# A change to a kernel

A Trainium2 kernel in Tile. Each change is traced through the code before it is run; then its result is given, and at the end why.

## The inputs

From the reference program:

~~~python
D_MODEL = 1024
BATCH = 1
SEQ = 1024
DEPTH = 1
N_MEM = 256
EPS = 1e-6
HEAD_DIM = 64
DIL_PATTERNS = ((128, 1), (512, 4), (2048, 16))
N_GROUPS = len(DIL_PATTERNS)
ATTN_SLOTS = 4
ATTN_HEADS = N_GROUPS * ATTN_SLOTS
ATTN_WIDTH = ATTN_HEADS * HEAD_DIM
ATTN_OUT = ATTN_SLOTS * HEAD_DIM
ROT_DIM = HEAD_DIM // 4
ROPE_THETA = 500000.0
CONV_WIDTH = 768
CONV_K = 3
MEM_HEADS = 4
MEM_HEAD_DIM = 128
MEM_WIDTH = MEM_HEADS * MEM_HEAD_DIM
N_BRANCH = 3
IN_SIZES = (ATTN_WIDTH, ATTN_WIDTH, ATTN_WIDTH, CONV_WIDTH, CONV_WIDTH, CONV_WIDTH,
            MEM_WIDTH, N_BRANCH * D_MODEL)
IN_COLS = sum(IN_SIZES)
IN_SPLITS = tuple(int(c) for c in np.cumsum(IN_SIZES)[:-1])
N_EXPERT_GROUPS = 4
EXPERTS_PER_GROUP = 8
N_EXPERTS = N_EXPERT_GROUPS * EXPERTS_PER_GROUP
TOP_K = 2
EXPERT_FF = 512
MOE_BLOCK = 256
kernel_name = 'hybrid_dilated_conv_mem_hmoe_block'
~~~

The reference program's inputs, by name, type and shape:

~~~text
x: float32 [1, 1024, 1024]
mem: float32 [1, 256, 1024]
positions: int32 [1, 1024]
g_mix: float32 [1, 1024]
g_mem: float32 [1, 1024]
w_in: float32 [1, 1024, 8192]
g_qn_attn: float32 [1, 64]
g_kn_attn: float32 [1, 64]
w_conv: float32 [1, 3, 768]
w_mem_kv: float32 [1, 1024, 1024]
g_qn_mem: float32 [1, 128]
g_kn_mem: float32 [1, 128]
w_proj_attn: float32 [1, 256, 1024]
w_proj_conv: float32 [1, 768, 1024]
w_proj_mem: float32 [1, 512, 1024]
w_out: float32 [1, 1024, 1024]
g_ffn: float32 [1, 1024]
w_router_group: float32 [1, 1024, 4]
b_router_group: float32 [1, 4]
w_router_expert: float32 [1, 1024, 32]
b_router_expert: float32 [1, 32]
w_gate: float32 [1, 32, 1024, 512]
w_up: float32 [1, 32, 1024, 512]
w_down: float32 [1, 32, 512, 1024]
~~~

## The kernel

This version passes the check below. Parts that the changes do not touch are left out, as marked.

~~~python
import math
from fractions import Fraction
from contextlib import ExitStack
import numpy as np
import concourse.bass as bass
import concourse.tile as tile
from concourse import mybir
from concourse.masks import make_identity
from concourse._compat import with_exitstack
F32 = mybir.dt.float32
F32R = mybir.dt.float32r
BF = mybir.dt.bfloat16
# ... lines 13 to 19 left out
P = 128
S = 1024
D = 1024
NT = S // P
KT = D // P
# ... lines 25 to 27 left out
HD = 64
ROT = 16
THETA = 500000.0
DILS = (1, 4, 8)
# ... lines 32 to 39 left out
class WStream:
# ... lines 41 to 52 left out
        t = self.raw.tile([P, 512], F32, name="wraw", tag="wraw")
# ... lines 54 to 60 left out
    def _split(self):
# ... lines 62 to 67 left out
        self.nc.scalar.activation(t[:, 0, :n], r, AF.Copy)
# ... lines 69 to 90 left out
class Emit:
# ... lines 92 to 94 left out
    def later(self, n, fn):
        self.q.append((self.t + n, len(self.q), fn))
    def _due(self, all_=False):
        while True:
            for k, (t, _, fn) in enumerate(self.q):
# ... lines 100 to 107 left out
    def unit(self, fn):
        while self.a and self.a[0][0] <= self.t:
            self.a.pop(0)[1]()
        fn()
        self.t += 1
        self._due()
# ... lines 114 to 120 left out
def tile_hybrid_block(ctx, tc, x, mem, positions, g_mix, g_mem, w_in, g_qn_attn, g_kn_attn,
# ... lines 122 to 132 left out
    const = ctx.enter_context(tc.tile_pool(name="const", bufs=1))
# ... lines 134 to 136 left out
    r8 = ctx.enter_context(tc.tile_pool(name="r8", bufs=6))
    m8 = ctx.enter_context(tc.tile_pool(name="m8", bufs=2))
    mm = ctx.enter_context(tc.tile_pool(name="mm", bufs=4, space=PSUM))
    tr = ctx.enter_context(tc.tile_pool(name="tr", bufs=2, space=PSUM))
# ... lines 141 to 145 left out
    E = Emit()
# ... lines 147 to 150 left out
    def bank(name="mmb"):
        return mm.tile([P, 512], F32, name=name, tag="mm")
    def trb(name="trb"):
        return tr.tile([P, 512], F32, name=name, tag="tr")
# ... lines 155 to 157 left out
        return small.tile(shape, dt, name=name, tag=name, **({"bufs": bufs} if bufs else {}))
# ... lines 159 to 183 left out
    def mm3(ps, l, r, first, last):
        (lh, ll), (rh, rl) = l, r
        nc.tensor.matmul(ps, lhsT=lh, rhs=rh, start=first, stop=False)
        nc.tensor.matmul(ps, lhsT=lh, rhs=rl, start=False, stop=False)
        nc.tensor.matmul(ps, lhsT=ll, rhs=rh, start=False, stop=last)
    def split(hi, lo, src, g=None):
        if g is None:
            nc.scalar.activation(hi, src, AF.Copy)
            nc.vector.tensor_tensor(lo, src, hi.bitcast(F32), OP.subtract)
        else:
            nc.scalar.activation(hi, src, AF.Copy, scale=g)
            nc.vector.scalar_tensor_tensor(lo, src, g, hi.bitcast(F32), op0=OP.mult, op1=OP.subtract)
    ident = const.tile([P, P], F32, name="ident")
    make_identity(nc, ident)
    gT = const.tile([P, 2, KT], F32, name="gT")
# ... lines 199 to 201 left out
    wraw = dense.enter_context(tc.tile_pool(name="wrawp", bufs=5))
# ... lines 203 to 208 left out
    def plan_qk(g):
        W["qk", g] = []
        for kt in range(KT):
# ... lines 212 to 218 left out
            gch = [blk(w_in_k, 2 * c, 2, C_GATE + b * 1024 + cb * 256, 256) for c in range(4)]
            pch = [blk(wpk, 2 * c, 2, cb * 256, 256) for c in range(nk // 2)]
            W["proj", b].append((gch, pch))
    def plan_conv():
        W["conv"] = []
        for j in range(6):
            W["conv"].append([ws.add([3, 128], [
                (0, 384, (3, 128),
                 w_in_k[:, kt, C_CONV:C_CONV + 2304].rearrange("p (s c) -> p s c", s=3)
                 [:, :, j * 128:(j + 1) * 128])]) for kt in range(KT)])
    def plan_wide(key, wk, c0):
        W[key] = [blk(wk, kt, 1, c0, 512) for kt in range(KT)]
    w_kv_k = w_mem_kv.rearrange("(k p) c -> p k c", p=P)
    def plan_v(g):
        W["v", g] = [blk(w_in_k, 2 * c, 2, C_V + g * 256, 256) for c in range(4)]
# ... lines 234 to 243 stand in the diff
    w_pa_k = w_proj_attn.rearrange("(k p) c -> p k c", p=P)
    W["proj0"] = [blk(w_pa_k, 0, 2, cb * 256, 256) for cb in range(4)]
    plan_conv()
    plan_proj(1, w_proj_conv, 6)
    plan_wide("qm", w_in_k, C_QM)
    plan_proj(2, w_proj_mem, 4)
    w_out_k = w_out.rearrange("(k p) c -> p k c", p=P)
    for h in range(2):
        plan_wide(("out", h), w_out_k, h * 512)
    MH = 128
    msc = MH ** -0.5
    hT = [r8.tile([P, 2, S], F32R, name=f"hT{k}", tag="r8") for k in range(6)]
    hT += [m8.tile([P, 2, S], F32R, name=f"hT{k}", tag="m8") for k in range(6, 8)]
    def hcols(kt, sl):
        return hT[kt][:, 0, sl], hT[kt][:, 1, sl]
    def head_norm(pool, ps, g_tile, bufs):
# ... lines 260 to 262 left out
        nc.vector.tensor_reduce(ss, sq.rearrange("p (h d) -> p h d", d=MH), AX.X, OP.add)
        y = rsqrt(ss, 4, 1.0 / MH)
        qn = pool.tile([P, 4, MH], F32, name="mqn", tag="mqn", bufs=bufs)
        nc.vector.tensor_tensor(qn, ps.rearrange("p (h d) -> p h d", d=MH),
                                y[:, :, None].to_broadcast([P, 4, MH]), OP.mult)
        nc.gpsimd.tensor_tensor(qn, qn, g_tile[:, None, :].to_broadcast([P, 4, MH]), OP.mult)
        return qn
    xt = [a8("xt") for _ in range(4)]
    xrow = [xt[i // 2][:, i % 2] for i in range(NT)]
    for i in range(4):
        nc.sync.dma_start(xrow[i], x[i * P:(i + 1) * P])
    ws.start()
    for i in range(4, NT):
        nc.sync.dma_start(xrow[i], x[i * P:(i + 1) * P])
    xm = b8("xm")
    at = ExitStack()
    atc = at.enter_context(tc.tile_pool(name="atc", bufs=1))
    atp = at.enter_context(tc.tile_pool(name="atp", bufs=2))
    t0s = ExitStack()
    t0 = t0s.enter_context(tc.tile_pool(name="t0", bufs=1))
    junk = atp.tile([P, 512], F32, name="stg", tag="stg", bufs=1).bitcast(BF)
    def square(ss, i, r):
        nc.scalar.activation(junk, r, AF.Square, accum_out=ss[:, i:i + 1])
    ssx_ = [st([P, 4], "ssr4", bufs=2) for _ in range(2)]
    def x_square(half, i):
        square(ssx_[half], i, xrow[4 * half + i])
    def x_scale(half):
        y = rsqrt(ssx_[half], 4, 1.0 / D)
        for i in range(4):
            r = xrow[4 * half + i]
            if i % 2:
                nc.scalar.activation(r, r, AF.Copy, scale=y[:, i:i + 1])
            else:
                nc.vector.tensor_scalar(r, r, y[:, i:i + 1], None, op0=OP.mult)
    def x_piece(half, kt):
        o = slice(half * 512, (half + 1) * 512)
        p = trb() if kt % 2 else smb()
        for a in range(4):
            nc.tensor.transpose(p[:, a * P:(a + 1) * P], xrow[4 * half + a][:, kt * P:(kt + 1) * P],
                                ident)
        split(hT[kt][:, 0, o], hT[kt][:, 1, o], p, gT[:, 0, kt:kt + 1])
    cs = atc.tile([P, 2, NT, 8], F32, name="cs")
    def rope_tables():
# ... lines 306 to 315 left out
        def parts(unit, bits, n):
            c, rem = [], unit
# ... lines 318 to 328 left out
        def turns(n, a, unit):
            nc.gpsimd.tensor_scalar(n, a, float(1 / unit), MAGIC, op0=OP.mult, op1=OP.add)
# ... lines 331 to 345 left out
            nc.gpsimd.tensor_tensor(ang, ang, tt, OP.add)
        for v in CA[5:]:
            less(ang, n1, v)
        wrap(ang)
        nc.gpsimd.tensor_scalar(ang, ang, 3.1415925, -3.1415925, op0=OP.min, op1=OP.max)
        def sines():
            nc.vector.tensor_scalar(tt, ang, -1.0, None, op0=OP.mult)
            nc.vector.tensor_tensor(tt, ang, tt, OP.max)
            hp = float(np.float32(math.pi / 2))
            nc.vector.tensor_scalar(tt, tt, -1.0, hp, op0=OP.mult, op1=OP.add)
            nc.vector.tensor_scalar(tt, tt, float(math.pi / 2 - hp), None, op0=OP.add)
            nc.scalar.activation(cs[:, 1], ang, AF.Sin)
            nc.scalar.activation(cs[:, 0], tt, AF.Sin)
        return sines
    og = {}
    jp = atc.tile([P, 256], F32, name="jp")
# ... lines 362 to 368 stand in the diff
    gqk = atc.tile([P, 2, HD], F32, name="gqk")
    nc.gpsimd.dma_start(gqk[:, 0], bc_rows(g_qn_attn, HD))
    nc.gpsimd.dma_start(gqk[:, 1], bc_rows(g_kn_attn, HD))
# ... lines 372 to 377 stand in the diff
        nc.vector.tensor_scalar(maskE[64:128], jp[64:128, :128], 0.0, None, op0=OP.is_le)
        nc.gpsimd.iota(par, pattern=[[1, 128]], base=128, channel_multiplier=-1)
        nc.vector.tensor_scalar(par, par, 1, None, op0=OP.bitwise_and)
        nc.vector.tensor_scalar(mask3, par, 0.0, None, op0=OP.is_equal)
        for m_ in (maskI, maskE, mask3):
            nc.vector.tensor_scalar(m_, m_, -1.0, -NEG, op0=OP.add, op1=OP.mult)
        nc.gpsimd.dma_start(gkm, bc_rows(g_kn_mem, MH))
        for kk in range(3):
            nc.gpsimd.dma_start(wc[:, :, kk], w_conv[0, kk].rearrange("(j p) -> p j", p=P))
        nc.scalar.activation(st([P, 1], "nb1", bufs=1), ident[:, 0:1], AF.Exp)
    PVLAG = (2, 2, 2)
    qT, kT, vv, statg = {}, {}, {}, {}
    def qk_chain(g, t, ps):
        dil = DILS[g]
        sq = smb("sq")
# ... lines 393 to 396 left out
        qn = atp.tile([P, 8, HD], F32, name="qn", tag="qn", bufs=3)
        nc.vector.tensor_tensor(qn, ps.rearrange("p (h d) -> p h d", d=HD),
                                y[:, :, None].to_broadcast([P, 8, HD]), OP.mult)
        qv = qn.rearrange("p (s h) d -> p s h d", s=2)
        nc.gpsimd.tensor_tensor(qv, qv, gqk[:, :, None, :].to_broadcast([P, 2, 4, HD]), OP.mult)
        rot = qn[:, :, 0:ROT].rearrange("p h (s e) -> p h s e", s=2)
        rA = atp.tile([P, 8, 2, 8], F32, name="rA", tag="rA", bufs=1)
        rB = atp.tile([P, 8, 2, 8], F32, name="rB", tag="rB", bufs=1)
# ... lines 405 to 410 left out
        def tp():
            if t == 0:
                qT[g], kT[g] = a8("qT"), a8("kT")
            p = trb()
            qf = qn.rearrange("p h d -> p (h d)")
            for c in range(4):
                nc.tensor.transpose(p[:, c * P:(c + 1) * P], qf[:, c * P:(c + 1) * P], ident)
            n = P // dil
            L = S // dil
            for c, dst in ((0, qT[g]), (1, kT[g])):
                for pr in range(2):
                    src = p[:, (2 * c + pr) * P:(2 * c + pr + 1) * P].rearrange(
                        "p (i r) -> p r i", r=dil)
                    d = dst[:, pr].rearrange("p (r i) -> p r i", r=dil)[:, :, t * n:(t + 1) * n]
                    if c == 0:
                        nc.scalar.activation(d, src, AF.Copy)
                    else:
                        nc.vector.tensor_copy(d, src)
        lag = {NT - 2: 4, NT - 1: 6} if g == 0 else {t_: 4 for t_ in range(NT - 3, NT)}
        E.later(4 if t == 0 else lag.get(t, 3), tp)
    def qk_units(g):
        def unit(t):
            def u():
                if (g, t) == (0, 0):
                    ws.pump(2)
                    for kt in range(4):
                        x_piece(0, kt)
                        ws.pump(kt > 0)
                ps = bank()
                for kt in range(KT):
                    w = ws.get(W["qk", g][kt])
                    mm3(ps, hcols(kt, slice(t * P, (t + 1) * P)), (w[:, 0], w[:, 1]),
                        kt == 0, kt == KT - 1)
                    if t == NT - 1:
                        ws.done(W["qk", g][kt], kt % 2)
                    if (g, t) == (0, 0) and kt + 4 < KT:
                        x_piece(0, kt + 4)
                        x_square(1, kt)
                        ws.pump()
                    if g == 0 and t in (2, 3) and kt % 2:
                        x_piece(1, 4 * (t - 2) + kt // 2)
                if (g, t) == (0, 0):
                    x_scale(1)
                    sines()
                    nc.sync.dma_start(xm, mem.rearrange("(a p) d -> p a d", p=P))
                qk_chain(g, t, ps)
                ws.pump()
            return u
# ... lines 459 to 488 stand in the diff
            memT.extend([b8("memT", F32R), b8("memT", F32R)])
        p = trb()
        for b_ in range(2):
            for a in range(2):
                kt = 2 * kp + b_
                nc.tensor.transpose(p[:, (2 * b_ + a) * P:(2 * b_ + a + 1) * P],
                                    xm[:, a, kt * P:(kt + 1) * P], ident)
        for b_ in range(2):
            kt = 2 * kp + b_
            v_ = memT[kt // 4].rearrange("p s (k m) -> p s k m", k=4)
            split(v_[:, 0, kt % 4], v_[:, 1, kt % 4], p[:, b_ * 256:(b_ + 1) * 256],
                  gT[:, 1, kt:kt + 1])
        if kp == 3:
            ss = st([P, 2], "ssr2", bufs=1)
            for a in range(2):
                square(ss, a, xm[:, a])
            mrs.append(rsqrt_pool(ss, 2, 1.0 / D))
            t0s.close()
    def mem_kv(key, m_):
        def u():
            ps = bank()
            for kt in range(KT):
                w = ws.get(W[key][kt])
                v_ = memT[kt // 4].rearrange("p s (k m) -> p s k m", k=4)
                c = slice(m_ * P, (m_ + 1) * P)
                mm3(ps, (v_[:, 0, kt % 4, c], v_[:, 1, kt % 4, c]), (w[:, 0], w[:, 1]),
                    kt == 0, kt == KT - 1)
                if m_ == 1:
                    ws.done(W[key][kt], kt % 2)
            stg = atp.tile([P, 512], F32, name="stg", tag="stg", bufs=1)
            r = mrs[0][:, m_:m_ + 1]
            if key == "mv":
# ... lines 521 to 527 stand in the diff
                ss = st([P, 4], "ssm4")
                nc.vector.tensor_reduce(ss, sq, AX.X, OP.add)
                y = rsqrt_pool(ss, 4, 1.0 / MH)
                nc.gpsimd.tensor_tensor(qn, qn, y[:, :, None].to_broadcast([P, 4, MH]), OP.mult)
                nc.gpsimd.tensor_tensor(qn, qn, gkm[:, None, :].to_broadcast([P, 4, MH]), OP.mult)
                def tp():
                    stg = atp.tile([P, 512], F32, name="stg", tag="stg", bufs=1)
                    p = trb()
                    for h in range(4):
                        nc.tensor.transpose(p[:, h * P:(h + 1) * P], qn[:, h], ident)
                    nc.vector.tensor_copy(stg, p)
                    nc.gpsimd.dma_start(
                        kv_d[:, 0:D].rearrange("p (h m) -> p h m", h=4)[:, :, m_ * P:(m_ + 1) * P],
                        stg.rearrange("p (h m) -> p h m", h=4))
                E.later(6, tp)
            ws.pump()
        return u
# ... lines 545 to 548 left out
    def softmax_unit(ps, nh, nk, mask, qt, h0, g):
        pt = atp.tile([P, 512], F32, name="pt", tag="pt", bufs=4)
        sg = statg[g]
        for h in range(nh):
            c = slice(h * nk, (h + 1) * nk)
# ... lines 554 to 558 left out
        for h in range(nh):
            c = slice(h * nk, (h + 1) * nk)
# ... lines 561 to 563 left out
    def pT_of(pt):
        p = trb()
        for c in range(4):
            nc.tensor.transpose(p[:, c * P:(c + 1) * P], pt[:, c * P:(c + 1) * P], ident)
        r = atp.tile([P, 512], F32, name="pTs", tag="pTs")
        nc.scalar.activation(r, p, AF.Copy)
        return r
    def att_units(g):
        dil = DILS[g]
        L = S // dil
        units = []
        q, k = qT[g], kT[g]
        v = vv[g].rearrange("p a (t c) -> p (a t) c", c=256)
        og[g] = b8(f"og{g}")
        ov = og[g].rearrange("p a (i r) -> p a r i", r=dil)
        sel = lambda T_, h: T_[(h % 2) * 64:(h % 2 + 1) * 64, h // 2]
        def four():
            b_ = [bank(), bank()]
            return [b_[h % 2][:, (h // 2) * P:(h // 2 + 1) * P] for h in range(4)]
        def interior(r, i0, kt0, qt, pr):
            t0_ = r * L + i0
            def u():
                ps = [bank()[:, :256] for _ in range(2)]
                for h in range(2):
                    nc.tensor.matmul(ps[h],
                                     lhsT=sel(q, 2 * pr + h)[:, t0_:t0_ + P],
                                     rhs=sel(k, 2 * pr + h)[:, kt0 * P:kt0 * P + 256],
                                     start=True, stop=True)
                pt = softmax_unit(ps, 2, 256, maskI, qt, 2 * pr, g)
                def pv():
                    r_ = pT_of(pt)
                    def fin():
                        po = smb("po")
                        for h in range(2):
                            for kb in range(2):
                                c = (2 * h + kb) * P
                                nc.tensor.matmul(
                                    po[h * 64:(h + 1) * 64, :P],
                                    lhsT=v[:, kt0 + kb, (2 * pr + h) * 64:(2 * pr + h + 1) * 64],
                                    rhs=r_[:, c:c + P], start=(kb == 0), stop=(kb == 1))
                        nc.vector.tensor_copy(ov[:, pr, r, i0:i0 + P], po[:, :P])
                    E.later(1, fin)
                E.ahead(PVLAG[g], pv)
                ws.pump()
            units.append(u)
        def edge(r, kt_hi, kt_lo, qt):
            base = r * L
            def u():
                ps = four()
                for h in range(4):
                    for s, (i0, kt_) in enumerate(((L - 64, kt_hi), (0, kt_lo))):
                        nc.tensor.matmul(ps[h][s * 64:(s + 1) * 64],
                                         lhsT=sel(q, h)[:, base + i0:base + i0 + 64],
                                         rhs=sel(k, h)[:, kt_ * P:(kt_ + 1) * P],
                                         start=True, stop=True)
                pt = softmax_unit(ps, 4, P, maskE, qt, 0, g)
                def pv():
                    r_ = pT_of(pt)
                    def fin():
                        po = smb("po")
                        for h in range(4):
                            for s, kt_ in enumerate((kt_hi, kt_lo)):
                                c = (h // 2) * P + s * 64
                                nc.tensor.matmul(
                                    po[(h % 2) * 64:(h % 2 + 1) * 64, c:c + 64],
                                    lhsT=v[:, kt_, h * 64:(h + 1) * 64],
                                    rhs=r_[:, h * P + s * 64:h * P + s * 64 + 64],
                                    start=True, stop=True)
                        pv_ = po[:, :256].rearrange("p (a c) -> p a c", a=2)
                        nc.vector.tensor_copy(ov[:, :, r, L - 64:L], pv_[:, :, :64])
                        nc.vector.tensor_copy(ov[:, :, r, 0:64], pv_[:, :, 64:])
                    E.later(1, fin)
                E.ahead(PVLAG[g], pv)
                ws.pump()
            units.append(u)
        def diag(T):
            def u():
                ps = four()
                for h in range(4):
                    nc.tensor.matmul(ps[h],
                                     lhsT=sel(q, h)[:, T * P:(T + 1) * P],
                                     rhs=sel(k, h)[:, T * P:(T + 1) * P], start=True, stop=True)
                pt = softmax_unit(ps, 4, P, mask3, T, 0, g)
                def pv():
                    r_ = pT_of(pt)
                    def fin():
                        po = smb("po")
                        for h in range(4):
                            nc.tensor.matmul(
                                po[(h % 2) * 64:(h % 2 + 1) * 64, (h // 2) * P:(h // 2 + 1) * P],
                                lhsT=v[:, T, h * 64:(h + 1) * 64], rhs=r_[:, h * P:(h + 1) * P],
                                start=True, stop=True)
                        nc.vector.tensor_copy(ov[:, :, T, :],
                                              po[:, :256].rearrange("p (a i) -> p a i", a=2))
                    E.later(1, fin)
                E.ahead(PVLAG[g], pv)
                ws.pump()
# ... lines 661 to 666 left out
        elif g == 1:
# ... lines 668 to 675 left out
    def put_stats(g):
# ... lines 677 to 683 left out
        elif g == 1:
# ... lines 685 to 690 left out
    def att_group(g, before, fillers, at):
        statg[g] = st([P, NT, 2, 4], "statg", bufs=2)
        for u in qk_units(g):
            E.unit(u)
        for u in before:
            E.unit(u)
        units = att_units(g)
        for i, u in enumerate(units):
            while at and at[0] == i:
                E.unit(fillers.pop(0))
                at.pop(0)
            E.unit(u)
        for u in fillers:
            E.unit(u)
        E.later(4, lambda: put_stats(g))
# ... lines 706 to 728 left out
    def combine(ftp, ee, sel, oT1):
        fT = ftp.tile([12, S], F32, name="fT")
        for hf in range(2):
            p = trb()
            for a in range(4):
                nc.tensor.transpose(p[:12, a * P:(a + 1) * P],
                                    ee[:, hf * 4 + a].rearrange("p g h -> p (g h)"), ident)
            nc.scalar.activation(fT[:, hf * 512:(hf + 1) * 512], p[:12], AF.Copy)
        for pr in range(2):
            oT[pr] = b8("oT0", F32R) if pr == 0 else oT1
            for hf in range(2):
                def u(pr=pr, hf=hf):
                    o = slice(hf * 512, (hf + 1) * 512)
                    for g in range(3):
                        ps = bank()
                        nc.tensor.matmul(ps, lhsT=sel[:, 2 * g + pr].rearrange("p a c -> p (a c)"),
                                         rhs=fT[:, o], start=True, stop=True)
                        nc.vector.tensor_tensor(og[g][:, pr, o], og[g][:, pr, o], ps, OP.mult)
                        if g:
                            nc.gpsimd.tensor_tensor(og[0][:, pr, o], og[0][:, pr, o],
                                                    og[g][:, pr, o], OP.add)
                    split(oT[pr][:, 0, o], oT[pr][:, 1, o], og[0][:, pr, o])
                E.later(1 + 2 * pr + hf, u)
    merged = []
    def gate_steps(chunks, jj, o, last, cuts=()):
        pg = bank()
        for kt in range(KT):
            w = ws.get(chunks[kt // 2])
            c = (kt % 2) * 256 + jj * P
            mm3(pg, (w[:, 0, c:c + P], w[:, 1, c:c + P]), hcols(kt, o), kt == 0, kt == KT - 1)
# ... lines 759 to 765 left out
    def proj_mm(chunks, nk, zT, jj, o, last):
        pp = bank()
        for kt in range(nk):
            w = ws.get(chunks[kt // 2])
            c = (kt % 2) * 256 + jj * P
            mm3(pp, (w[:, 0, c:c + P], w[:, 1, c:c + P]), (zT[kt][:, 0, o], zT[kt][:, 1, o]),
# ... lines 772 to 775 left out
    halves = [(jj, hf, slice(hf * 512, (hf + 1) * 512), jj == 1 and hf == 1)
              for jj in range(2) for hf in range(2)]
    def gate0(cb, jj, hf, o, last, raw=False, cuts=()):
# ... lines 779 to 782 left out
        def end():
            pg = next(g)
            if len(merged) <= cb:
                E.flush()
                merged.append(a8("merged"))
            m_ = merged[cb][:, jj, o]
            if raw:
                nc.scalar.activation(m_, pg, AF.Copy)
                E.later(40, lambda: nc.scalar.activation(m_, m_, AF.Sigmoid))
            else:
                nc.scalar.activation(m_, pg, AF.Sigmoid)
            ws.pump()
        return [step] * len(cuts) + [end]
    def proj0(cb, jj, hf, o, last):
        def u():
            pp = proj_mm([W["proj0"][cb]], 2, oT, jj, o, last)
            m_ = merged[cb][:, jj, o]
            nc.vector.tensor_tensor(m_, pp, m_, OP.mult)
            ws.pump()
        E.unit(u)
    def project(b, nk, zT, tp_, mid=None, gates={}):
        for cb in range(4):
            gch, pch = W["proj", b][cb]
            for jj, hf, o, last in halves:
                def u(jj=jj, hf=hf, o=o, last=last, cb=cb, gch=gch, pch=pch):
                    pg = gates.pop((cb, jj, hf), None) or gate_mm(gch, jj, o, last)
                    sg = tp_.tile([P, 512], F32, name="sg", tag="sg")
                    nc.scalar.activation(sg, pg, AF.Sigmoid)
                    if mid and last and cb == 3:
                        mid()
                    pp = proj_mm(pch, nk, zT, jj, o, last)
                    m_ = merged[cb][:, jj, o]
                    nc.vector.tensor_tensor(sg, pp, sg, OP.mult)
                    nc.gpsimd.tensor_tensor(m_, m_, sg, OP.add)
                    ws.pump()
                E.unit(u)
    gate_units = [(cb,) + h for cb in range(4) for h in halves]
# ... lines 820 to 835 stand in the diff
    for u in sum(g0[4:6], []):
        E.unit(u)
    at.close()
    with tc.tile_pool(name="oT1p", bufs=1) as o1p:
        oT1 = o1p.tile([P, 2, S], F32R, name="oT1")
        with tc.tile_pool(name="ftp", bufs=1) as ftp:
            ee, sel = group_weights(ftp)
            for u in sum(g0[6:10], []):
                E.unit(u)
            combine(ftp, ee, sel, oT1)
            for u in sum(g0[10:], []):
                E.unit(u)
            assert not (E.q or E.a)
        for g_ in gate_units:
            proj0(*g_)
    with tc.tile_pool(name="zp", bufs=1) as zp:
        zT = [b8(f"zT{j}", F32R) for j in range(4)]
        zT += [zp.tile([P, 2, S], F32R, name=f"zT{j}", tag=f"zT{j}") for j in range(4, 6)]
        with tc.tile_pool(name="cvp", bufs=1) as cv:
# ... lines 855 to 857 left out
            for j in range(6):
                cxs = {}
                def cpart(s, hf, j=j):
                    ps = bank()
                    o = slice(hf * 512, (hf + 1) * 512)
                    for kt in range(KT):
                        w = ws.get(W["conv"][j][kt])
                        c = s * P
                        mm3(ps, (w[:, 0, c:c + P], w[:, 1, c:c + P]), hcols(kt, o),
                            kt == 0, kt == KT - 1)
                        if s == 1 and hf == 1:
                            ws.done(W["conv"][j][kt])
                    if s == 0:
                        cxs[hf] = cv.tile([P, 512], F32, name="cx", tag="cx", bufs=2)
                        nc.scalar.activation(cxs[hf], ps, AF.Copy)
                    elif s == 2:
                        nc.vector.tensor_tensor(up[:, 1 + hf * 512:1 + (hf + 1) * 512], ps, cxs[hf],
                                                OP.mult)
                    else:
                        y = cv.tile([P, 512], F32, name="yc", tag="cx", bufs=2)
                        nc.scalar.activation(y, up[:, hf * 512:hf * 512 + 512], AF.Copy,
# ... lines 879 to 886 left out
                for s in (0, 2, 1):
                    for hf in range(2):
                        E.unit(lambda s=s, hf=hf: cpart(s, hf))
        with tc.tile_pool(name="pjc", bufs=2) as pj:
# ... lines 891 to 899 left out
    gqm = mp.tile([P, MH], F32, name="gqm")
    nc.gpsimd.dma_start(gqm, bc_rows(g_qn_mem, MH))
# ... lines 902 to 905 left out
    def mem_q(t):
        ps = bank()
        for kt in range(KT):
            w = ws.get(W["qm"][kt])
            mm3(ps, hcols(kt, slice(t * P, (t + 1) * P)), (w[:, 0], w[:, 1]), kt == 0, kt == KT - 1)
# ... lines 911 to 916 left out
    def mem_qT(t):
        qn = mq.pop(t)
        p = trb()
        for h in range(4):
            nc.tensor.transpose(p[:, h * P:(h + 1) * P], qn[:, h], ident)
        qm = mpt.tile([P, 4, P], F32, name="qm", tag="qm", bufs=1)
        nc.scalar.activation(qm, p.rearrange("p (h m) -> p h m", h=4), AF.Copy)
        return qm
    def mem_s(t, qm):
        sps, nbs = [], []
        for hp in range(2):
            ps = bank()
# ... lines 929 to 936 left out
        def softmax():
            dns = []
            for hp in range(2):
                pt = mpt.tile([P, 512], F32, name="mpP", tag="mpP", bufs=4)
                dn = st([P, 2], "mdn")
                for h in range(2):
                    c = slice(h * 256, (h + 1) * 256)
# ... lines 944 to 947 left out
            for hp in range(2):
                nc.vector.reciprocal(dns[hp], dns[hp])
                pv_ = mP[t, hp].rearrange("p (h m) -> p h m", h=2)
                nc.gpsimd.tensor_tensor(pv_, pv_, dns[hp][:, :, None].to_broadcast([P, 2, 256]),
                                        OP.mult)
        return softmax
    def mem_pT(t, hp):
        pt = mP.pop((t, hp))
        p = trb()
        for c in range(4):
            nc.tensor.transpose(p[:, c * P:(c + 1) * P], pt[:, c * P:(c + 1) * P], ident)
        r_ = mpt.tile([P, 512], F32, name="mPT", tag="mPT", bufs=1)
        nc.scalar.activation(r_, p, AF.Copy)
        return r_
    def mem_pv(t, hp, r_):
        tok = slice(t * P, (t + 1) * P)
# ... lines 964 to 975 left out
        jj, hf, o, last = halves[i]
# ... lines 977 to 980 left out
    for t in range(NT + 3):
        def u(t=t):
            q = mem_q(t) if t < NT else mem_fill(t - NT)
            a, b = t - 2, t - 3
            next(q)
            qm = mem_qT(a) if 0 <= a < NT else None
            if carry:
                mem_pv(*carry.pop())
            if t == NT + 2:
                r_ = mem_pT(b, 0)
            next(q)
            soft = mem_s(a, qm) if qm is not None else None
            next(q)
            if 0 <= b and t < NT + 2:
                r_ = mem_pT(b, 0)
            if soft:
                soft()
            next(q)
            if b >= 0:
                mem_pv(b, 0, r_)
                carry.append((b, 1, mem_pT(b, 1)))
            for _ in q:
                pass
            if t < NT:
                mq[t] = head_norm(mpt, mq[t], gqm, 2)
            ws.pump()
        E.unit(u)
    mem_pv(*carry.pop())
    mps.close()
    def msplit(t):
        m_ = m8.tile([P, 2, KT, P], F32R, name="mt", tag="m8")
        for cb in range(4):
            c = slice(2 * cb, 2 * cb + 2)
            split(m_[:, 0, c], m_[:, 1, c], merged[cb][:, :, t * P:(t + 1) * P])
        return m_
# ... lines 1016 to 1019 left out
    iob = post.tile([P, P], BF, name="iob")
    iot = post.tile([P, NE], F32, name="iot")
    tri = post.tile([P, P], BF, name="tri")
    ones = post.tile([P, P], BF, name="ones")
    pcol = post.tile([P, 1], F32, name="pcol")
    aux = post.tile([P, NT, 9], BF, name="aux")
    base = post.tile([P, 9], BF, name="base")
# ... lines 1027 to 1038 left out
    wr = op_.tile([P, KT, 36], F32, name="wr")
    gfT = op_.tile([P, KT], F32, name="gfT")
# ... lines 1041 to 1048 left out
    def router_consts():
        nc.gpsimd.tensor_tensor(wr, wr, gfT[:, :, None].to_broadcast([P, KT, 36]), OP.mult)
# ... lines 1051 to 1053 left out
        for t_ in xe:
            nc.gpsimd.memset(t_, 0.0)
# ... lines 1056 to 1066 left out
    E.later(4, router_loads)
    E.later(6, router_consts)
# ... lines 1069 to 1072 left out
    class XStream:
# ... lines 1074 to 1106 left out
        def split(self, eng=None):
# ... lines 1108 to 1110 left out
            nc.scalar.activation(t[:, 0], src, AF.Copy)
# ... lines 1112 to 1149 left out
    class Routing:
        def __init__(self, pool):
# ... lines 1152 to 1156 left out
            self.M = T("Mh", [P, 2, NT, NE], BF)
# ... lines 1158 to 1200 left out
        def rest(self):
# ... lines 1202 to 1230 left out
            for k in range(3):
                part = aux[:, :, 3 + 2 * k:5 + 2 * k].rearrange("p t c -> p c t")
                nc.vector.tensor_copy(part, r)
                if k < 2:
                    nc.vector.tensor_tensor(r, r, part, OP.subtract)
    RT = {}
    def slot_rows(pool, e, engs):
        RT[e] = []
        for i in range(NT):
            R = pool.tile([P, CAP], BF, name="R", tag="R", bufs=8)
# ... lines 1241 to 1250 left out
    def slots(e, weights=True, rows=True):
# ... lines 1252 to 1254 left out
        for i, R in enumerate(RT.pop(e)):
            nc.tensor.matmul(v[:, o:n], lhsT=R, rhs=aux[:, i, o:n], start=False, stop=(i == NT - 1))
        es = slice(e, e + 1)
# ... lines 1258 to 1277 left out
    def scale_rows(t, y):
        h2 = H2.pop(t)
        nc.scalar.activation(h2, h2, AF.Copy, scale=y)
        nc.scalar.dma_start(hbuf[t * P:(t + 1) * P], h2)
    H2 = {}
    def tail(t, hf):
        xr = x1[t // 2][:, t % 2]
        o = slice(hf * 512, (hf + 1) * 512)
# ... lines 1286 to 1288 left out
        if hf == 1:
# ... lines 1290 to 1292 left out
            elif t == NT - 2:
# ... lines 1294 to 1307 left out
        def tp():
            if (hf, t) == (1, NT - 1):
                xT = last[:, 1, 0:512]
            else:
                xT = op_.tile([P, 512], F32, name="x1T", tag="x1T")
            p = trb()
            for a in range(4):
                nc.tensor.transpose(p[:, a * P:(a + 1) * P],
                                    xr[:, hf * 512 + a * P:hf * 512 + (a + 1) * P], ident)
            nc.scalar.activation(xT, p, AF.Copy)
            def lgt():
                ps = smb("lgp")
                for a in range(4):
                    nc.tensor.matmul(ps[:, :36], lhsT=xT[:, a * P:(a + 1) * P],
                                     rhs=wr[:, 4 * hf + a], start=(a == 0), stop=(a == 3))
                if hf == 0:
                    nc.vector.tensor_copy(lg[:, t], ps[:, :36])
                else:
                    nc.vector.tensor_tensor(lg[:, t], ps[:, :36], lg[:, t], OP.add)
            return lgt
        return norm, tp
    route = Routing(post)
    late = {}
    for hf in range(2):
        for t in range(NT):
            def u(t=t, hf=hf):
# ... lines 1334 to 1336 left out
                m_ = mts.pop((hf, t))
                ps = bank()
                for kt in range(KT):
                    w = ws.get(W["out", hf][kt])
                    mm3(ps, (m_[:, 0, kt], m_[:, 1, kt]), (w[:, 0], w[:, 1]),
                        kt == 0, kt == KT - 1)
                    if t == NT - 1:
                        ws.done(W["out", hf][kt])
                    if kt == 2 and "tp" in late:
                        late["lgt"] = late.pop("tp")()
# ... lines 1347 to 1357 left out
                norm, late["tp"] = tail(t, hf)
# ... lines 1359 to 1362 left out
                elif hf == 1 and t == 7:
                    late["norm"] = norm
                elif hf == 1 and t % 2:
# ... lines 1366 to 1370 left out
            E.unit(u)
    E.flush()
# ... lines 1373 to 1377 left out
    lgt = late["tp"]()
# ... lines 1379 to 1385 left out
    slots(0, weights=False)
    gather(0)
    slot_rows(moe, 1, (nc.vector,))
    slots(1, weights=False)
    gather(1)
    slot_rows(moe, 2, (nc.vector,))
    slots(2, weights=False)
# ... lines 1393 to 1397 left out
    def xeT(e):
        v = xe[e % 2][:CAP].rearrange("p (c a) -> p a c", a=KT)
        t = m8.tile([P, 2, KT, CAP], F32R, name="xT", tag="m8")
        for q in range(2):
            p = trb()[:, :4 * CAP]
            for a in range(4):
                nc.tensor.transpose(p[:, a * CAP:(a + 1) * CAP], v[:, 4 * q + a], ident[:CAP, :CAP])
# ... lines 1405 to 1407 left out
    def proj_e(k, e, mid=None):
        ps = bank()[:CAP]
        t = XT[e]
        for a in range(KT):
# ... lines 1412 to 1415 left out
            c = slice((a % 2) * 512, (a % 2 + 1) * 512)
            mm3(ps, (t[:, 0, a], t[:, 1, a]), (w[:, 0, c], w[:, 1, c]), a == 0, a == KT - 1)
# ... lines 1418 to 1421 left out
        ps = proj_e(0, e, (lambda: actT_e(e - 1)) if e else None)
# ... lines 1423 to 1425 left out
        ps = proj_e(1, e)
# ... lines 1427 to 1429 left out
    def actT_e(e):
        v = ACT_.pop(e).rearrange("p (c a) -> p a c", a=4)
        p = trb()[:, :4 * CAP]
        for a in range(4):
            nc.tensor.transpose(p[:, a * CAP:(a + 1) * CAP], v[:, a], ident[:CAP, :CAP])
        t = moe.tile([P, 4, CAP], F32, name="aT", tag="aT")
        nc.scalar.activation(t, p.rearrange("p (a c) -> p a c", a=4), AF.Copy)
        AT[e] = t
    def down_e(e):
        t = AT.pop(e)
        ps = [bank()[:CAP], bank()[:CAP]]
# ... lines 1441 to 1449 left out
        for h in range(2):
            nc.scalar.activation(y[:, h * 512:(h + 1) * 512], ps[h], AF.Copy,
# ... lines 1452 to 1463 left out
        slots(e, rows=False)
# ... lines 1465 to 1472 left out
    for e in range(NE):
# ... lines 1474 to 1478 left out
        elif e:
# ... lines 1480 to 1487 left out
        elif e == 1:
            late_weights(2, 4)
        elif e == 2:
# ... lines 1491 to 1495 left out
    def overflow():
        ov = ExitStack()
        op_ = ov.enter_context(tc.tile_pool(name="ovf", bufs=1))
        T = lambda name, sh, dt=F32: op_.tile(sh, dt, name=name)
# ... lines 1500 to 1502 left out
        for k_ in (1, 2, 4, 8, 16):
            nc.vector.tensor_copy(cu2, cum)
            nc.vector.tensor_tensor(cum[:, k_:], cu2[:, k_:], cu2[:, :NE - k_], OP.add)
# ... lines 1506 to 1515 left out
        with tc.For_i(0, n_ovf, 1):
# ... lines 1517 to 1535 left out
            for i in range(NT):
                R = op_.tile([P, P], BF, name="o_R", tag="o_R", bufs=2)
# ... lines 1538 to 1563 left out
            xT = T("o_xT", [P, KT, P])
            v = xo.rearrange("p (c a) -> p a c", a=KT)
            for q in range(2):
                p = trb()
                for a in range(4):
                    nc.tensor.transpose(p[:, a * P:(a + 1) * P], v[:, 4 * q + a], ident)
# ... lines 1570 to 1578 left out
            for src in (g_r, u_r):
                ps = bank()
# ... lines 1581 to 1589 left out
            p = trb()
            av = gs.rearrange("p (c a) -> p a c", a=4)
            for a in range(4):
                nc.tensor.transpose(p[:, a * P:(a + 1) * P], av[:, a], ident)
            aT = T("o_aT", [P, 4, P])
            nc.vector.tensor_copy(aT, p.rearrange("p (a c) -> p a c", a=4))
            py = [bank(), bank()]
# ... lines 1597 to 1603 left out
            for c in range(2):
                o = slice(c * 512, (c + 1) * 512)
# ... lines 1606 to 1618 left out
def kernel(**inputs):
# ... lines 1620 to 1629 left out
    for i, (shape, dtype) in enumerate(_OUTS):
# ... lines 1631 to 1636 left out
~~~

## The check

Each version is built for the chip and then run in the instruction-level simulator with its race detector on. The run must end, and the outputs must be finite and agree with the reference within bounds. A version can fail by a data race, a semaphore race, a deadlock, NaN or inf, wrong values, a read of memory that it has not written, or a refusal by the build. The simulator fills memory that was never written with NaN and refuses most reads of bytes that still belong to an earlier tile. Tile gives a tile its slot at its first write; tiles of one tag take their slots in the order in which the code first writes them, while other ready work may be reordered; a deadlock over slots is found when the kernel is built. The race detector takes semaphore waits and drains, with what follows from them, as order. Queue order serves between TensorE's matmuls and transposes, except in the row-tile case below; on another engine it does not order a compute instruction's write after an earlier compute instruction's read, whatever the distance. It also counts as data races, when nothing orders them, two engines on one PSUM bank and 32-partition quadrant, reads included; two matmuls from different row tiles of one tiling mode into one bank and quadrant; and two Pool instructions in which different Q7 cores both read or both write the same 16 partitions, the cores being counted from each operand's start partition. A wait on an engine's compute instruction covers its earlier compute instructions. Most reads of SBUF or PSUM bytes last written under another tensor's name are refused, padding included.

## Change 1, to the kernel above

~~~diff
--- before.py
+++ after.py
@@ -234,10 +234,10 @@
     plan_qk(0)
     plan_v(0)
     plan_v(1)
+    plan_wide("mk", w_kv_k, 0)
+    plan_wide("mv", w_kv_k, 512)
     plan_qk(1)
     plan_v(2)
-    plan_wide("mk", w_kv_k, 0)
-    plan_wide("mv", w_kv_k, 512)
     plan_qk(2)
     W["gate0"] = [[blk(w_in_k, 2 * c, 2, C_GATE + cb * 256, 256) for c in range(4)]
                   for cb in range(4)]
@@ -362,7 +362,6 @@
     maskI = atc.tile([P, 256], F32, name="maskI")
     maskE = atc.tile([P, 128], F32, name="maskE")
     mask3 = atc.tile([P, 128], F32, name="mask3")
-    mtmp = atc.tile([P, 256], F32, name="mtmp")
     par = atc.tile([P, 128], I32, name="par")
     gkm = atc.tile([P, MH], F32, name="gkm")
     wc = const.tile([P, 6, 3], F32, name="wc")
@@ -372,6 +371,7 @@
     def att_consts():
         nc.gpsimd.iota(jp, pattern=[[1, 256]], base=0, channel_multiplier=-1,
                        allow_small_or_imprecise_dtypes=True)
+        mtmp = atp.tile([P, 512], F32, name="stg", tag="stg", bufs=1)[:, :256]
         nc.vector.tensor_scalar(mtmp, jp, 0.0, None, op0=OP.is_ge)
         nc.vector.scalar_tensor_tensor(maskI, jp, 128.0, mtmp, op0=OP.is_le, op1=OP.mult)
         nc.vector.tensor_scalar(maskE[0:64], jp[0:64, :128], 0.0, None, op0=OP.is_ge)
@@ -459,30 +459,50 @@
         return [unit(t) for t in range(NT)]
     def v_units(g):
         dil = DILS[g]
-        def vcols(kt, part, T):
-            h = hT[kt][:, part]
+        vts = {}
+        def turn(p, ct, T):
             if dil == 1:
-                return h[:, T * P:(T + 1) * P]
-            if dil == 4:
-                return h.rearrange("p (i r) -> p r i", r=4)[:, T // 2, (T % 2) * P:(T % 2 + 1) * P]
-            return h.rearrange("p (i r) -> p r i", r=8)[:, T, :]
-        def unit(T):
-            def u():
-                if T == 0:
+                cols = [vts[ct, T // 4][:, (T % 4) * P:(T % 4 + 1) * P]]
+            elif dil == 4:
+                cols = [vts[ct, T % 2].rearrange("p (i r) -> p r i", r=4)[:, T // 2]]
+            else:
+                cols = [vts[ct, hf].rearrange("p (i r) -> p r i", r=8)[:, T] for hf in range(2)]
+            n = P // len(cols)
+            for k, c in enumerate(cols):
+                nc.tensor.transpose(p[k * n:(k + 1) * n], c, ident)
+        def tp(ct, q):
+            def f():
+                if g not in vv:
                     vv[g] = a8("vv")
                 v = vv[g].rearrange("p a (t c) -> p (a t) c", c=256)
-                ps = bank()[:, :256]
+                p = trb()
+                for a in range(4):
+                    turn(p[:, a * P:(a + 1) * P], ct, 4 * q + a)
+                d = v[:, 4 * q:4 * q + 4, ct * P:(ct + 1) * P]
+                pv_ = p.rearrange("p (a c) -> p a c", a=4)
+                if q:
+                    nc.scalar.activation(d, pv_, AF.Copy)
+                else:
+                    nc.vector.tensor_copy(d, pv_)
+            return f
+        def unit(ct, hf):
+            o = slice(hf * 512, (hf + 1) * 512)
+            def u():
+                vts[ct, hf] = atp.tile([P, 512], F32, name="vT", tag="vT", bufs=3)
+                ps = bank()
                 for kt in range(KT):
                     w = ws.get(W["v", g][kt // 2])
-                    o = (kt % 2) * 256
-                    mm3(ps, (vcols(kt, 0, T), vcols(kt, 1, T)),
-                        (w[:, 0, o:o + 256], w[:, 1, o:o + 256]), kt == 0, kt == KT - 1)
-                    if T == NT - 1 and kt % 2:
+                    c = (kt % 2) * 256 + ct * P
+                    mm3(ps, (w[:, 0, c:c + P], w[:, 1, c:c + P]), hcols(kt, o), kt == 0, kt == KT - 1)
+                    if ct == 1 and hf == 1 and kt % 2:
                         ws.done(W["v", g][kt // 2], 0)
-                nc.scalar.activation(v[:, T], ps, AF.Copy)
+                nc.scalar.activation(vts[ct, hf], ps, AF.Copy)
+                if hf == 1:
+                    for q in range(2):
+                        E.later(1, tp(ct, q))
                 ws.pump()
             return u
-        return [unit(T) for T in range(NT)]
+        return [unit(ct, hf) for ct in range(2) for hf in range(2)]
     memT, mrs = [], []
     def mem_rows(kp):
         if kp == 0:
@@ -521,7 +541,7 @@
                 nc.scalar.activation(stg, ps, AF.Copy, scale=r)
                 nc.gpsimd.dma_start(kv_d[:, D + m_ * 512:D + (m_ + 1) * 512], stg)
             else:
-                qn = atp.tile([P, 4, MH], F32, name="mkn", tag="mkn", bufs=2)
+                qn = atp.tile([P, 4, MH], F32, name="mkn", tag="qn", bufs=3)
                 nc.scalar.activation(qn.rearrange("p h d -> p (h d)"), ps, AF.Copy, scale=r)
                 sq = stg.rearrange("p (h d) -> p h d", d=MH)
                 nc.gpsimd.tensor_tensor(sq, qn, qn, OP.mult)
@@ -820,16 +840,16 @@
     def first_v(i, u):
         def f():
             u()
-            if i == 1:
+            if i == 0:
                 att_consts()
-            if 2 < i < 7:
-                mem_rows(i - 3)
+            if i:
+                for kp in ((0,), (1, 2), (3,))[i - 1]:
+                    mem_rows(kp)
         return f
-    att_group(0, [first_v(i, u) for i, u in enumerate(v_units(0))], v_units(1),
-              [1, 2, 4, 6, 8, 10, 12, 14])
-    v2 = v_units(2)
-    att_group(1, v2[:4], v2[4:] + [mem_kv(k_, m_) for k_ in ("mk", "mv") for m_ in range(2)],
-              [0, 1, 3, 5, 7, 8, 9, 11])
+    att_group(0, [first_v(i, u) for i, u in enumerate(v_units(0))],
+              v_units(1) + [mem_kv(k_, m_) for k_ in ("mk", "mv") for m_ in range(2)],
+              [1, 3, 5, 7, 9, 11, 13, 14])
+    att_group(1, [], v_units(2), [1, 4, 7, 10])
     g0 = [gate0(*g_, raw=i < 4, cuts=((3,), (3,), (1, 3, 5), (1, 3, 5))[i] if i < 4 else ())
           for i, g_ in enumerate(gate_units)]
     att_group(2, g0[0] + g0[1], g0[2] + g0[3], [0, 1, 2, 3, 4, 5, 6])
~~~

### Trace

1. The diff, hunk by hunk.
 - `plan_wide("mk"...)` and `("mv"...)` move ahead of `plan_qk(1)`: the weight stream order changes.
 - The `mtmp` const tile (1 KiB per partition) goes. `att_consts` takes a slice of a new tile on tag "stg" (bufs=1).
 - `v_units`: 8 units of [128 tokens, 256] become 4 units of [128 channels, 512 tokens]. A new SBUF tag "vT" (3 x 2 KiB) appears, and deferred `tp` transposes go through `trb()` into `vv[g]`.
 - `mkn` joins tag "qn", bufs=3.
 - `first_v` and the two `att_group` calls redistribute `mem_rows` and `mem_kv`.

2. Weight order. Plan: qk0, v0, v1, mk, mv, qk1, v2, qk2, gate0. Use: `att_group(0)` runs qk0, then v0 as `before`, then fillers v1, mk, mv. `att_group(1)` runs qk1 and then fillers v2. `att_group(2)` runs qk2 and then gate0. The sequences agree. The inside of `WStream` (ring depth, `get`, `pump`) is left out; nothing printed shows a requirement that fewer pumps break.

3. V matmul shapes. `lhsT` is `w[:, 0, c:c+P]` with c = (kt%2)*256 + ct*128, so 0, 128, 256 or 384, within 512. `rhs` is `hcols(kt, o)`, [128, 512]. The output is `bank()`, [128, 512] fp32, exactly 2 KiB and one bank. `mm3` gives w_hi·h_hi + w_hi·h_lo + w_lo·h_hi, the same cross terms as before with the roles swapped. `start` is set only at kt=0 and the bank holds one group. Weights are released only in unit (1,1) at odd kt, after both halves of each chunk are read.

4. Token mapping.
 - dil 1: T=5 takes `vts[ct,1]` columns 128..255, tokens 640..767. The old slice `T*P` gives the same.
 - dil 4: T=3 takes half 1, r=1, tokens 512+4i+1. The old form took r=1, i from 128, tokens 4(128+i)+1: equal.
 - dil 8: T=7 takes r=7 from both halves, 64 columns each, placed at partitions 0..63 and 64..127. The old form took i=0..127: equal.

 The evacuation writes `v[:, 4q:4q+4, ct*P:(ct+1)*P]`, [128,4,128], from `p` viewed as [128,4,128]. Over ct in {0,1} and q in {0,1}, all 8x256 values per partition of `vv` are written.

5. Are the dil-8 transposes legal? Input [128, 64], output 64 partitions starting at 0 or 64, identity [128,128], all fp32. Output starts of 0/32/64/96 are the column-tile positions that the Trainium skill allows. Both use the full 128 input rows, so they are not different row tiles; they write different quadrants, and TensorE order covers them. Each transpose overwrites its own columns, so cleared accumulate bits in the bank harm nothing.

6. The vT slots. Tiles (0,0), (0,1), (1,0) fill three; (1,1) needs the slot of (0,0). Its readers, `tp(0,0)` and for dilations 4 and 8 also `tp(0,1)`, are queued by `E.later(1, ...)` in unit (0,1). `unit` does `self.t += 1` and then `_due()`, so they come right after that unit or, at worst, one unit later, still before (1,1) is written. The transposes need only (0,*) data, `trb` and `vv`, so there is no cycle. The next group's tiles follow the same way.

7. Does `vv[g]` exist when `att_units(g)` reads it in Python? Group 0: created by `tp(0,0)` around the second of four `before` units. Group 1: created during group 0's attention, v1 fillers at i=1,3,5,7. Group 2: fillers at i=1,4,7,10 of group 1. First PV reads come after `PVLAG` 2 and a later 1, after the last `tp(1,*)` of group 0 (due after unit 3 at lag 1). The order of a8 tiles (qT0, kT0, vv0, vv1, qT1, kT1, vv2, qT2, kT2) is unchanged.

8. The shared one-slot tag "stg". `junk` is the first "stg" tile, written by `square`, and is used again in `mem_rows(3)`: `square(ss, a, xm[:, a])`. `mtmp` is now first written in `att_consts`, in unit 0, before `mem_rows(3)` in unit 3. Can this deadlock? The first `tensor_scalar(mtmp, ...)` must wait until `junk` is released, after those squares.
 - What the squares need: `xm` from its DMA, the fresh `ssr2` tile, and earlier writes to `junk`. None comes from `mtmp`.
 - What waits for `mtmp`: the `scalar_tensor_tensor` into `maskI`, that mask's scaling, then the softmax of attention units, which is coded after unit 3.
 - Work between on VectorE: `tp` copies, `split` subtractions, maskE/mask3. None reads `mtmp`, so they are ready work and may be placed ahead of the blocked write.
 - Their PSUM banks (tr, bufs=2) therefore drain, transposes go on, and ScalarE reaches the squares.

 No cycle exists. `mtmp` writes 256 columns and only those are read, so no stale name is read either.

9. Later "stg" tiles: mk0, mk1, mv0 and mv1 units and the mk `tp` tiles, in code order. Each is finished by a reduction, copy or DMA that needs no later "stg". `mtmp` ends with maskI.

10. "mkn" on tag "qn": [4,128] and [8,64] fp32 are both 2 KiB. Group 0's last qn is transposed 6 units after its unit: four V units, u0, then the first filler. mk0 stands at i=9, well after. mk0's `tp` is due after u9, u10, mk1, u11, u12, mv0; mk1's after u11, u12, mv0, u13, mv1, u14. Both precede group 1's first qn, so the three slots suffice.

11. `first_v`: i=1 gives kp 0, i=2 gives (1,2), i=3 gives (3), in order; `memT` is extended at kp 0 before use. `mrs[0]`, `memT` and `gkm` all come before mk0 at i=9. Group 0 has eight fillers and eight positions up to 14, as the old list also had.

12. Space. The change adds 6 KiB (vT) and drops 4 KiB (mkn) and 1 KiB (mtmp): about +1 KiB. The total cannot be formed, since many tiles are left out.

13. Engine conflicts. The q=0 evacuation is on VectorE, the q=1 one on ScalarE, from two separate `trb` banks; no new instruction gives GpSimd a PSUM operand. `vv` writes by both engines go to disjoint ranges, and the PV reads are waits that Tile tracks.

14. Weighing. The riskiest new access is the write of `mtmp` in the slot that `junk` holds. It closes because `square(ss, a, xm[:, a])` needs nothing from `mtmp`. What remains open is SBUF space and the unseen stream ring. The forecast is a pass.

Verdict before the run: it passes the check (chance of passing: 75 in 100).

### Result

The version deadlocked.

~~~text
DeadlockException: Deadlock detected!
Tile stg_989 (needed by I-990, InstTensorScalarPtr from kernel.py::375) is waiting for a slot of tag 'stg' (without tag= or offset=, a tile's tag is its name) of pool 'atp' (bufs=1); all of that tag's slots are held by stg_148.
Tile wraw_1036 (needed by I-1037, InstDMACopy from kernel.py::58) is waiting for a slot of tag 'wraw' (without tag= or offset=, a tile's tag is its name) of pool 'wrawp' (bufs=5); all of that tag's slots are held by wraw_889, wraw_900, wraw_911, wraw_945, wraw_986.
Tile trb_1059 (needed by I-1060, InstMatmult from kernel.py::472) is waiting for a slot of tag 'tr' of pool 'tr' (bufs=2); all of that tag's slots are held by trb_1040, trb_1049.
If the tiles on a line above must be live at the same time, raise bufs= for their tag or give some of them another tag.
  line 1653, in kernel: with _tile.TileContext(nc) as tc:
~~~

## Trying a fix

`stg_989` is `mtmp` at line 375, refused because `stg_148`, `junk`, holds the only slot. Change 1's new tile in `att_consts` is written in V unit 0, but `junk` is last written by the squares in `mem_rows(3)`, after unit 3. VectorE work such as the `split` and `tp` copies did not pass the blocked write, so `trb_1040` and `trb_1049` stayed held, `trb_1059` waited, and `wraw` filled behind. The mask needs no slot: `maskI` can hold its own first comparison.

The shortened `before` lists bring an ordering slip in group 1. Group 1 has none, yet its last transposes are due 4 units after their projection, so the first attention unit reads unwritten `qT` and `kT`. Group 0 has four against a lag of 6. Enough units must precede attention to meet the lag.

~~~diff
--- before.py
+++ after.py
@@ -372,7 +372,6 @@
         nc.gpsimd.iota(jp, pattern=[[1, 256]], base=0, channel_multiplier=-1,
                        allow_small_or_imprecise_dtypes=True)
-        mtmp = atp.tile([P, 512], F32, name="stg", tag="stg", bufs=1)[:, :256]
-        nc.vector.tensor_scalar(mtmp, jp, 0.0, None, op0=OP.is_ge)
-        nc.vector.scalar_tensor_tensor(maskI, jp, 128.0, mtmp, op0=OP.is_le, op1=OP.mult)
+        nc.vector.tensor_scalar(maskI, jp, 0.0, None, op0=OP.is_ge)
+        nc.vector.scalar_tensor_tensor(maskI, jp, 128.0, maskI, op0=OP.is_le, op1=OP.mult)
         nc.vector.tensor_scalar(maskE[0:64], jp[0:64, :128], 0.0, None, op0=OP.is_ge)
         nc.vector.tensor_scalar(maskE[64:128], jp[64:128, :128], 0.0, None, op0=OP.is_le)
@@ -427,5 +426,5 @@
                     else:
                         nc.vector.tensor_copy(d, src)
-        lag = {NT - 2: 4, NT - 1: 6} if g == 0 else {t_: 4 for t_ in range(NT - 3, NT)}
+        lag = {NT - 2: 4, NT - 1: 4} if g == 0 else {t_: 4 for t_ in range(NT - 3, NT)}
         E.later(4 if t == 0 else lag.get(t, 3), tp)
     def qk_units(g):
@@ -850,5 +849,5 @@
               v_units(1) + [mem_kv(k_, m_) for k_ in ("mk", "mv") for m_ in range(2)],
               [1, 3, 5, 7, 9, 11, 13, 14])
-    att_group(1, [], v_units(2), [1, 4, 7, 10])
+    att_group(1, v_units(2), [], [])
     g0 = [gate0(*g_, raw=i < 4, cuts=((3,), (3,), (1, 3, 5), (1, 3, 5))[i] if i < 4 else ())
           for i, g_ in enumerate(gate_units)]
~~~

No tile of tag `stg` now stands between `junk` and its last square, and the in-place product reads and writes the same elements. Four V units raise the count to 12 before attention, past the last transposes' due time of 11, in groups 0 and 1. Weight order stays qk1, v2, qk2. What remains is space, about 1 KiB more than the original, and the left-out stream ring and tile counts. These leave moderate risk. Chance of passing: 77 in 100.

The patched version was refused by the build.

~~~text
DOES NOT COMPILE: (Matmult: I-2608)Source Kernel "kernel:"File "kernel.py",line 471 [INTERNAL_ERROR] [NCC_IBIR151] PSUM partition on transpose matrix multiplication outputs must be 0, got partition 64 instead!
[cut]
~~~

### A second try, on top of the first

The first fault is gone: the version as patched no longer deadlocks and reaches the back end, which refuses one the deadlock hid. NCC_IBIR151 on I-2608, line 471, says that a transpose's PSUM output must start at partition 0 and got 64; the rest is cut. Change 1's `turn` brings it about: for dilation 8, `cols` has two entries, `n` is 64, and `k = 1` transposes into `p[64:128]`. Trace step 5 allowed this as a column tile, which serves an ordinary matmul but not a transpose. Dilations 1 and 4 have one entry and start at 0. The repair must keep both halves on their partitions; a plain matmul against `ident` gives the same product, and `fin` already writes 64-row outputs at partition 64 from 128 input rows.

~~~diff
--- before.py
+++ after.py
@@ -468,6 +468,9 @@
                 cols = [vts[ct, hf].rearrange("p (i r) -> p r i", r=8)[:, T] for hf in range(2)]
             n = P // len(cols)
-            for k, c in enumerate(cols):
-                nc.tensor.transpose(p[k * n:(k + 1) * n], c, ident)
+            if len(cols) == 1:
+                nc.tensor.transpose(p, cols[0], ident)
+            else:
+                for k, c in enumerate(cols):
+                    nc.tensor.matmul(p[k * n:(k + 1) * n], lhsT=c, rhs=ident, start=True, stop=True)
         def tp(ct, q):
             def f():
~~~

Both dilation-8 outputs become ordinary fp32 matmuls at partitions 0 and 64, a form that the `po` writes already use. Each has `start=True` on columns written once per half, so cleared bits lose nothing, and both use all 128 input rows, so no row tiles differ. The product with ones and zeros may round slightly, as the kernel's other fp32 matmuls do. Remaining risk is a further refusal, or a race or value fault seen only in simulation. Chance of passing: 82 in 100.

The patched version passed the check.

The run confirms that both refusals are cured; the patched version was not run on a chip. It gives up group 1's V fillers between attention units. For group 0 the ordering slip rests on left-out unit lists, and no run tested the lag, the group 1 hunk or the rounding alone. Three units would meet the due time of 11.

## Why change 1 failed

With bufs=1, a tile's first write waits for release of the previous tile, so an access of that tile coded later is safe only if it, and all that it needs, can run while the write is blocked. Here the squares came later, and the PSUM drains ahead of them did not get past the write. This is read from the code and the first message. Before the change `mtmp` had a slot of its own, and the next "stg" tile came in `mem_kv`, after the squares.

The second rule is the build's: a transpose's PSUM output starts at partition 0. The old `vcols` form needed no V transpose.

On a chip. The build stops while the instructions are being ordered, so no program exists and nothing reaches a chip.

The trace in hindsight. Step 8 found the exact place, asked about deadlock and closed it wrongly: "they are ready work and may be placed ahead of the blocked write". That work may be reordered was read as a promise that everything behind the blocked write would be. Testing data dependencies alone, it concluded "No cycle exists". Printed code showed the danger: `bufs=1`, `att_consts()` at i == 0, the release only at i == 3, and between them PSUM banks drained in part by `nc.vector` instructions, with two "tr" buffers.

Step 14 repeated the closing line. Step 5 asked whether the dilation-8 transposes are legal and took the column-tile positions for the answer; the build holds transposes to a stricter rule.

Step 7 checked that `vv[g]` exists but not that the last q/k `tp()` calls still precede the first attention unit once the `before` lists shrink. With no unit between, group 1's transposes for t = 5, 6 and 7 were not yet coded at that point. Whether group 0's first unit reads tile 7 rests on left-out lines, and no run showed either fault.

The count in step 12 stands. Step 10 counts one unit too many: `later` stores `self.t + n` and `unit` adds one before `_due()`, so a `tp` with lag 6 likely runs after the fifth unit that follows its own, for mk0 after u12 and for group 0's last qn after u0. The comparison in `_due` is left out. The conclusion of step 10, that three slots suffice, is not harmed; the patched version shortens the lag of that last qn to 4.

To carry over. When a scratch tile is moved onto a bufs=1 tag, check whether every access of the tag's previous tile is coded before the new tile's first write. If one is not, show that it, and all that it needs, can run while that write is blocked. Do not rely on the scheduler placing later work, such as PSUM drains on the same engine, past the blocked write. Check a transpose's output partition against the rule for transposes: a start that is legal for a matmul may be refused.
